# A change to a kernel

A Trainium2 kernel in raw Bass. Each change is traced through the code before it is run; then its result is given, and at the end why.

## The inputs

From the reference program:

~~~python
D_MODEL = 2048
BATCH = 1
SEQ = 256
DEPTH = 1
MIX_WIDTH = D_MODEL
RWKV_WIDTH = MIX_WIDTH // 2
CONV_WIDTH = MIX_WIDTH - RWKV_WIDTH
HEAD_DIM = 64
RWKV_HEADS = RWKV_WIDTH // HEAD_DIM
CONV_GROUPS = CONV_WIDTH // HEAD_DIM
CONV_K = 3
DECAY_LORA = max(32, int(round(1.8 * RWKV_WIDTH ** 0.5 / 32)) * 32)
AAA_LORA = max(32, int(round(1.8 * RWKV_WIDTH ** 0.5 / 32)) * 32)
GATE_LORA = max(32, int(round(0.6 * RWKV_WIDTH ** 0.8 / 32)) * 32)
RWKV_COLS = 3 * RWKV_WIDTH + DECAY_LORA + AAA_LORA + GATE_LORA
CONV_COLS = 3 * CONV_WIDTH
IN_COLS = RWKV_COLS + CONV_COLS
NORM_EPS = 1e-6
GN_EPS = 64e-5
PEER_HEADS = 8
N_KEYS = 128
N_EXPERTS = N_KEYS * N_KEYS
PEER_QUERY_DIM = 256
PEER_HALF = PEER_QUERY_DIM // 2
PEER_TOPK = 16
PEER_TOKEN_BLOCK = 128
kernel_name = 'hybrid_rwkv7_shortconv_peer_layer'
_drawn_inputs = setup_inputs
def setup_inputs(seed: int = 0) -> dict:
    key = jax.random.key(seed)
    ks = jax.random.split(key, 32)
    L, D = DEPTH, D_MODEL
    nrm = lambda k, shape, std: jax.random.normal(k, shape, jnp.float32) * std
    return {
        'x': nrm(ks[0], (BATCH, SEQ, D), 1.0),
        'c': nrm(ks[1], (BATCH, D), 1.0),
        'ada_w': nrm(ks[2], (L, D, 6 * D), 0.5 * D ** -0.5),
        'ada_b': nrm(ks[3], (L, 6 * D), 0.01),
        'pre_mix_w': 1.0 + nrm(ks[4], (L, D), 0.02),
        'post_mix_w': 1.0 + nrm(ks[5], (L, D), 0.02),
        'w_in': nrm(ks[6], (L, D, IN_COLS), D ** -0.5),
        'rwkv_mix': jax.random.uniform(ks[7], (L, RWKV_COLS), jnp.float32),
        'w0': -1.0 + nrm(ks[8], (L, RWKV_WIDTH), 0.5),
        'w_up': nrm(ks[9], (L, DECAY_LORA, RWKV_WIDTH), 0.1),
        'a0': nrm(ks[10], (L, RWKV_WIDTH), 0.1),
        'a_up': nrm(ks[11], (L, AAA_LORA, RWKV_WIDTH), 0.5 * AAA_LORA ** -0.5),
        'g_up': nrm(ks[12], (L, GATE_LORA, RWKV_WIDTH), GATE_LORA ** -0.5),
        'k_k': 0.85 + nrm(ks[13], (L, RWKV_WIDTH), 0.05),
        'k_a': 1.0 + nrm(ks[14], (L, RWKV_WIDTH), 0.05),
        'r_k': nrm(ks[15], (L, RWKV_HEADS, HEAD_DIM), 0.1),
        'ln_x_w': 1.0 + nrm(ks[16], (L, RWKV_WIDTH), 0.02),
        'ln_x_b': nrm(ks[17], (L, RWKV_WIDTH), 0.01),
        'conv_w': nrm(ks[18], (L, CONV_K, CONV_WIDTH), CONV_K ** -0.5),
        'conv_norm_w': 1.0 + nrm(ks[19], (L, CONV_WIDTH), 0.02),
        'w_out': nrm(ks[20], (L, MIX_WIDTH, D), MIX_WIDTH ** -0.5),
        'pre_ffn_w': 1.0 + nrm(ks[21], (L, D), 0.02),
        'post_ffn_w': 1.0 + nrm(ks[22], (L, D), 0.02),
        'w_q': nrm(ks[23], (L, D, PEER_HEADS * PEER_QUERY_DIM), D ** -0.5),
        'sub_keys_1': nrm(ks[24], (L, PEER_HEADS, N_KEYS, PEER_HALF), PEER_HALF ** -0.5),
        'sub_keys_2': nrm(ks[25], (L, PEER_HEADS, N_KEYS, PEER_HALF), PEER_HALF ** -0.5),
        'expert_u': nrm(ks[26], (L, N_EXPERTS, D), D ** -0.5),
        'expert_v': nrm(ks[27], (L, N_EXPERTS, D), (PEER_HEADS * PEER_TOPK) ** -0.5),
    }
def setup_inputs(seed=0):
    import zlib
    import numpy as np
    out = dict(_drawn_inputs(seed))
    spreads = {}
    factors = {'k_k': 2.943, 'ln_x_w': 3.373, 'ln_x_b': 5.758, 'post_ffn_w': 8.0}
    for name, (base, spread) in spreads.items():
        noise = np.random.default_rng([zlib.crc32(name.encode()), seed]).standard_normal(out[name].shape)
        drawn = base * np.exp(spread * noise) if base else spread * noise
        out[name] = __import__('jax').numpy.asarray(drawn.astype(out[name].dtype))
    for name, factor in factors.items():
        out[name] = (out[name] * factor).astype(out[name].dtype)
    return out
~~~

## The kernel

This version passes the check below. Parts that the changes do not touch are left out, as marked.

~~~python
from contextlib import ExitStack
import math
import numpy as np
import concourse.bass as bass
from concourse import mybir
ALU = mybir.AluOpType
ACT = mybir.ActivationFunctionType
AX = mybir.AxisListType
F32 = mybir.dt.float32
I32 = mybir.dt.int32
U32 = mybir.dt.uint32
BF16 = mybir.dt.bfloat16
P = 128
D = 2048
T = 256
TB = T // P
KC = D // P
VECS = 6
VEC_ORDER = (1, 0, 2, 3, 4, 5)
SL = 2048
# ... lines 21 to 25 left out
R, K, V, B, C, X_ = range(6)
# ... lines 27 to 31 left out
CH = 64
# ... lines 33 to 36 left out
HEADS, TOPK, NKEYS = 8, 16, 128
KTOP = HEADS * TOPK
# ... lines 39 to 53 left out
    def __init__(self, sem, names, lead=False):
        self.sem, self.names, self.per = sem, names.split(), len(names.split())
# ... lines 56 to 64 left out
def build_layer(nc, x, cols, ada, w_in, w_tail, lora_up, keys,
                u_dense, u_rows, v_dense, v_rows, out, codes):
    with ExitStack() as ctx:
        arena_size = 53200
        arena = ctx.enter_context(nc.sbuf_tensor("arena", [P, arena_size], F32))
        ps = ctx.enter_context(nc.psum_tensor("ps", [P, 4096], F32))
        top = [0]
        def take(n):
            a = top[0]
            top[0] += n
            assert top[0] <= arena_size, top[0]
            return a
        def view(a, *shape):
            n = int(np.prod(shape))
            v = arena[:, a:a + n]
            if len(shape) == 2:
                v = v.rearrange("p (a b) -> p a b", a=shape[0])
            if len(shape) == 3:
                v = v.rearrange("p (a b c) -> p a b c", a=shape[0], b=shape[1])
            if len(shape) == 4:
                v = v.rearrange("p (a b c d) -> p a b c d", a=shape[0], b=shape[1], c=shape[2])
            return v
        def new(*shape):
            return view(take(int(np.prod(shape))), *shape)
        def sem(name):
            return ctx.enter_context(nc.semaphore(name))
        def bank(b, lo=0, hi=512):
            return ps[:, b * 512 + lo:b * 512 + hi]
# ... lines 93 to 96 left out
            return v.rearrange("p a q t -> p q a t")
        def bank3(b, n):
# ... lines 99 to 104 stand in the diff
        lmask = new(LEVELS, CH)
        bones, bmean = new(P), new(P)
        identc, strict, incl, zeros = new(CH), new(CH), new(CH), new(CH)
        top[0] = max(top[0], front_at + 5 * TB * P)
        cst = new(4)
# ... lines 110 to 114 left out
        sx, bias = new(TB, 4), new(4)
        modt = new(KC)
        ring_at = take(0)
# ... lines 118 to 151 left out
        X, XT, T1 = new(2, 2, CH), new(2, 2, CH), new(2, 2, CH)
# ... lines 153 to 169 left out
        u32 = lambda v: v.bitcast(U32)
        dense_at = arena_size - NKEYS * T
        half_at = [dense_at, dense_at + NKEYS * P]
        dense = view(dense_at, TB, NKEYS // 2, 2 * P).rearrange("p b j (t e) -> p b j t e", e=2)
        top[0] = ring_at
        tile_at = [take(KU * P), take(KU * P)]
        top[0] = max(top[0], ring_at + SL)
        route_at = take(0)
        repl = new(D // 4)
        cand = new(2, TOPK * TOPK)
        v16, i16 = new(2 * 2, TOPK), new(2 * 2, TOPK)
# ... lines 181 to 198 stand in the diff
        tile_at += [take(KU * P), take(KU * P)]
        assert take(0) <= dense_at, (take(0), dense_at)
        u_tile = [view(a, KU, P) for a in tile_at]
        kept_at = [junk_at + GU + n * KU * P for n in range(6)] + [acc_at + n * KU * P for n in range(6)] + [q_at + KC // 4 * T + n * KU * P for n in range(2)]
        kept_at = [kept_at[n] for n in KEPT_ORDER]
# ... lines 204 to 209 stand in the diff
        total = [view(b * GV, GV) for b in range(TB)]
        pick_at = TB * GV
        v_tile_at = [ring_at, pick_at + 5 * P, dense_at - VD, dense_at - 2 * VD]
        assert v_tile_at[1] + VD <= KC * T and v_tile_at[3] >= row_at + (UROWS - 1) * GU
# ... lines 214 to 221 stand in the diff
        gw2, xf = view(half_at[0], D), view(half_at[0] + D, TB, D)
        ff = [view(half_at[0] + (TB + 1) * D, D), view(half_at[1], D)]
        squares = view(half_at[1] + D, D)
        land = [sem(f"slot_landed{s}") for s in range(RING)]
        early_land = [sem(f"early_landed{s}") for s in range(ADA_SLOTS - 2)]
        w_used, ada_used = sem("weight_tile_used"), sem("ada_tile_used")
# ... lines 228 to 244 left out
        pm = Steps(sem("pe_mixing"), "lts lt akt vtr atr btr ktr Xt0 u1 " + " ".join(f"T1_{m}" + " bon" * (m == 1) + f" X{m}" + (f" Xt{m}" if m < LEVELS - 1 else "") for m in range(1, LEVELS)) +
# ... lines 246 to 255 left out
        a2 = Steps(sem("act_output"), "gw1 " + " ".join(f"lnm{b} expm{b} sx{b}0 sx{b}1 sx{b}2 sx{b}3 ln{b} exp{b}" for b in range(TB)) + " " + ACT_H + " rows")
        v2 = Steps(sem("vec_output"), "s2a s2 ga1 " + " ".join(f"sq{b} sb{b} mx{b}0 mx{b}1 mx{b}2 mx{b}3 {'m5 ga2 ' * b}sy{b} sz{b} xn{b}0 xn{b}1" for b in range(TB)) + " " + VEC_H)
        p2 = Steps(sem("pe_output"), "gate1 " + " ".join(f"tr{k}" for k in range(0, KC, 2)) + " rows")
# ... lines 259 to 266 left out
        numbers = sem("numbers_made")
# ... lines 268 to 272 left out
        kept_land = [sem(f"kept_u_tile_landed{s}") for s in range(len(kept_tile))]
        v_tile_land = [sem(f"v_tile_landed{s}") for s in range(len(v_tile))]
# ... lines 275 to 283 stand in the diff
        wT_ps, wT_out = sem("weights_turned"), sem("turned_weights_evacuated")
        pool_w, vec_w = sem("weighted_one_hot_by_pool"), sem("weighted_one_hot_by_vec")
# ... lines 286 to 316 left out
        def _(sp):
# ... lines 318 to 331 left out
            for t in range(3):
                m = WSLOTS + t
                sp.wait_ge(w_used, m - WSLOTS + 1)
# ... lines 335 to 339 left out
            def round_loads(i, last):
# ... lines 341 to 343 left out
                for t in range(8):
                    if t < 6 and not last:
                        sp.wait_ge(w_used, i * 6 + (LORA + 6 + t - WSLOTS + 1))
                        s = (LORA + t) % WSLOTS
                        sp.dma_start(ring[:, s, :], tile_of(w_in, i * 6 + (LORA + 6 + t))).then_inc(land[s], 16)
                    if last and t < 6:
                        sp.wait_ge(w_used, LORA + 6 * PAIRS - WSLOTS + t + 1)
# ... lines 351 to 368 left out
            for n in range(6, 22):
                m = LORA + 6 * PAIRS + n
                sp.wait_ge(w_used, m - WSLOTS + 1)
# ... lines 372 to 378 left out
            sp.wait_ge(w_used, WOUT + 16)
# ... lines 380 to 396 left out
            for q in range(4, 10):
                sp.wait_ge(w_used, WOUT + 16 + 6 + q - 3)
# ... lines 399 to 423 stand in the diff
                    sp.wait_ge(u_dot, last_use(UROWS - 1))
                sp.dma_start(v_tile[j % len(v_tile)], v_dense[j - NKEYS]).then_inc(v_tile_land[j % len(v_tile)], 16)
                piece, at = divmod(j - 4 - NKEYS - (TB + 1) * D // P, 8)
# ... lines 427 to 437 left out
        def _(pool):
# ... lines 439 to 457 left out
            const(nc.gpsimd.affine_select(out=ident, in_=ident, compare_op=ALU.not_equal, fill=1.0, base=0,
                                          pattern=[[-1, P]], channel_multiplier=1))
            for m in range(LEVELS):
# ... lines 461 to 464 left out
                for r in HALVES:
                    after()
                    const(nc.gpsimd.affine_select(out=v[r], in_=v[r], compare_op=ALU.is_ge, fill=0.0, base=0,
                                                  pattern=[[-2 * size, CH // (2 * size)], [0, size]], channel_multiplier=1))
                    after()
                    const(nc.gpsimd.affine_select(out=v[r], in_=v[r], compare_op=ALU.is_ge, fill=0.0, base=size - 1,
                                                  pattern=[[2 * size, CH // (2 * size)], [0, size]], channel_multiplier=-1))
            for r in HALVES:
                for v, op, fill, step in ((identc, ALU.not_equal, 1.0, -1), (strict, ALU.is_gt, 0.0, 1), (incl, ALU.is_ge, 0.0, 1)):
                    after()
                    const(nc.gpsimd.affine_select(out=v[r, :], in_=v[r, :], compare_op=op, fill=fill, base=0,
                                                  pattern=[[step, CH]], channel_multiplier=-step))
# ... lines 477 to 521 left out
            def gather(row, table, b, k, landed):
                nc.gpsimd.indirect_dma_start(
                    out=row, out_offset=None, in_=table[:, :],
                    in_offset=bass.IndirectOffsetOnAxis(ap=i32(idx[:, b, k:k + 1]), axis=0)).then_inc(landed, 16)
            pool.wait_ge(w_used, WOUT + 16 + 2)
            nc.gpsimd.iota(iota, [[1, P]], base=0, channel_multiplier=0, allow_small_or_imprecise_dtypes=True).then_inc(numbers, 1)
            made = [1]
            def number(ins):
                made[0] += 1
# ... lines 531 to 552 stand in the diff
                    return
                if q in (0, P // 4, P // 4 + 1):
                    pool.wait_ge(wT_out, 4 * q // P + 1)
                if q >= len(pick_w):
                    pool.wait_ge(token_ps, q - len(pick_w) + 1)
                for i in pool_tokens(q):
                    t = 4 * q + i
                    last = nc.gpsimd.tensor_scalar(pick_w[q % len(pick_w)][i], iota, idx2T[:, t:t + 1], wT[:, t:t + 1],
# ... lines 561 to 571 left out
            for n in range(TB * KTOP):
                b, k = divmod(n, KTOP)
                if n == 0:
                    for q in range(TB * KTOP - WEIGH_AT, P // 4):
                        weigh(q)
                    pool.wait_ge(tile_ps, NKEYS)
# ... lines 578 to 588 left out
        def _(act):
            act.dma_start(colp, cols).then_inc(cols_in, 16)
# ... lines 591 to 604 left out
            for k in range(KC):
                act.wait_ge(v0.sem, v0.at(f"n{k // EK}"))
                act.wait_ge(a0.sem, a0.at(f"e{k - k % 2}"))
                a0.done(nc.scalar.activation(hT[:, k, :], hT[:, k, :], ACT.Identity,
                                             bias=modc[:, 1, k:k + 1], scale=s1c[:, k:k + 1]), f"h{k}")
            def z_copy(m, dst):
                act.wait_ge(w_used, m + 1)
                nc.scalar.activation(dst, bank(6 + z_bank[0] % 2, 0, T), ACT.Copy).then_inc(z_out, 1)
                z_bank[0] += 1
            def z_copy_first(m, dst):
                act.wait_ge(w_used, m + 1)
                nc.scalar.activation(dst, bank(m, 0, T), ACT.Copy).then_inc(z_out, 1)
# ... lines 617 to 645 left out
            def act_round(i, par, last):
# ... lines 647 to 656 left out
                rows = lambda v: v.rearrange("p a b c -> p (a b) c")
                whole = lambda v: v.rearrange("p a b c -> p (a b c)")
# ... lines 659 to 672 left out
                for m in range(1, LEVELS):
                    copies(f"T1_{m}")
                    act.wait_ge(pm.sem, pm.at(f"X{m}", i))
# ... lines 676 to 716 left out
            def mix_square(g, b):
                if g or b:
                    act.wait_ge(m_sq, 2 * g + b)
                nc.scalar.activation(junk[:, 0:GROUP], bank(OUT_BANKS[g][b]), ACT.Square, accum_out=ss[:, b * 4 + g:b * 4 + g + 1]).then_inc(m_sq, 1)
            for g in range(3):
                act.wait_ge(w_used, WOUT + 4 * (g + 1))
                for b in range(TB):
                    mix_square(g, b)
            for b in range(TB):
                act.wait_ge(w_used, WOUT + 16) if b else act.wait_ge(first_block, 1)
# ... lines 727 to 741 left out
            for k in ACT_K:
                act.wait_ge(p2.sem, p2.at(f"tr{k - k % 2}"))
                a2.done(nc.scalar.activation(h2T[:, k, :], bank(k // 2, k % 2 * T, k % 2 * T + T), ACT.Identity,
                                             bias=modc[:, 3, k:k + 1], scale=s2c[:, k:k + 1]), f"h{k}")
            for g in range(4):
                act.wait_ge(w_used, WOUT + 16 + 4 * (g + 1))
                for h in range(2):
                    nc.scalar.activation(qT[:, 2 * h:2 * h + 2, :], bank3(2 * (g % 2) + h, 2), ACT.Copy).then_inc(q_out, 1)
                if g == 0:
                    act.wait_ge(p2.sem, p2.at("rows"))
                    a2.done(nc.scalar.activation(junk[:, 0:GU], ps[:, 2048:2048 + GU], ACT.Copy), "rows")
                if g == 0:
                    act.wait_ge(stored, 16)
                for b in range(TB):
                    act.wait_ge(sc_ps, 2 * g + b + 1)
                    nc.scalar.activation(scores[b][:, 4 * g:4 * g + 4, :], bank3(4 + 2 * (g % 2) + b, 4), ACT.Copy).then_inc(sc_out, 1)
# ... lines 758 to 774 stand in the diff
                        gv = gate[:, b, g * 2 * TOPK:(g + 1) * 2 * TOPK]
                        nc.scalar.activation(gv, gv, ACT.Exp).then_inc(ar, 1)
                if j == NKEYS - 2:
                    act.wait_ge(idxT_ps, 1)
                    nc.scalar.activation(idx2T, bank(7, 0, T), ACT.Copy).then_inc(idxT_out, 1)
                    one_hot(0)
                nc.scalar.activation(dense[:, :, j // 2, :, j % 2], bank(5 + j % 2, 0, T).rearrange("p (b t) -> p b t", b=TB), ACT.Copy).then_inc(tile_out, 1)
            def by_token(q):
                b, t = divmod(4 * q, P)
# ... lines 784 to 790 stand in the diff
            def gelu(b):
                act.wait_ge(act_done, b + 1)
                nc.scalar.activation(wv[:, b, :], actv[:, b, :], ACT.Gelu).then_inc(gelu_done, 1)
            def square(src, col, to, name):
                fa.done(nc.scalar.activation(to, src, ACT.Square, accum_out=ss[:, col:col + 1]), name)
            def norm(b):
                act.wait_ge(fa.sem, fa.at(f"sums{b}"))
                fa.done(nc.scalar.activation(ss[:, 14 + b:15 + b], ss[:, 8 + b:9 + b], ACT.Identity, bias=ss[:, 12 + b:13 + b]), f"mean{b}")
# ... lines 799 to 819 left out
            for n in range(4):
                half, w = divmod(n, 2)
                act.wait_ge(gw2_ps, half + 1)
                nc.scalar.activation(gate2[:, w, 8 * half:8 * half + 8, :], bank(3 + 4 * w).rearrange("p (k c) -> p k c", c=CH), ACT.Copy).then_inc(gw2_out, 1)
            act.wait_ge(tile_ps, NKEYS + 2 * D // P)
            for b in range(TB):
                act.wait_ge(v_sum, (b + 1) * KTOP)
# ... lines 827 to 832 left out
        def _(pe):
            mm = nc.tensor.matmul
# ... lines 835 to 881 left out
            for m in range(LORA + 3):
# ... lines 883 to 886 left out
                last.then_inc(w_used, 1)
# ... lines 888 to 895 left out
            def first_quarter(n):
# ... lines 897 to 902 left out
                if q == 3:
                    last.then_inc(w_used, 1)
# ... lines 905 to 933 left out
            def out_chunk(g, n):
# ... lines 935 to 937 left out
                if n % KT == KT - 1:
                    last.then_inc(w_used, 1)
            def pe_round(i, par, last_round):
                S = pm
                state = [0]
                def fill(point):
                    while last_round and state[0] < OUT_AT[point]:
# ... lines 945 to 949 left out
                        if state[0] % (TB * KT) == 0:
                            last.then_inc(w_used, 1)
                    while not last_round and state[0] < FILL_AT[point]:
# ... lines 953 to 958 left out
                        if e == 7:
                            last.then_inc(w_used, 1)
# ... lines 961 to 971 left out
                def turned(b, at, t, name):
# ... lines 973 to 997 left out
                for m in range(1, LEVELS):
                    pe.wait_ge(gm.sem, gm.at(f"m{m}", i))
                    pe.wait_ge(am.sem, am.at(f"X{m - 1}", i))
# ... lines 1001 to 1085 left out
            def groups(g, b0):
                for j in range(TILES):
# ... lines 1088 to 1104 left out
                    last.then_inc(w_used, 1)
                    if g and j == 0:
                        score(g - 1)
            def rows(col, banks, first=0):
# ... lines 1109 to 1129 left out
            for b in range(TB):
                for n in range(KC):
                    last = out_block(3, n, b)
                    if b and n % KT == KT - 1:
                        last.then_inc(w_used, 1)
# ... lines 1135 to 1152 left out
            def score(g):
                pe.wait_ge(q_out, 2 * (g + 1))
                if g == 0:
                    pe.wait_ge(keys_in, 16)
                    pe.wait_ge(a2.sem, a2.at("rows"))
# ... lines 1158 to 1167 left out
            for g in range(4):
# ... lines 1169 to 1171 left out
                if g == 0:
                    p2.done(h_rows(0, 2048), "rows")
            score(3)
            pe.wait_ge(sc_out, 2 * 2 + 1)
# ... lines 1176 to 1188 stand in the diff
                    for b in range(TB):
                        last = nc.tensor.transpose(bank(7, b * P, (b + 1) * P), idx2f[:, b, :], ident)
                    last.then_inc(idxT_ps, 1)
                    pe.wait_ge(u_dot, KTOP)
                    pe.wait_ge(numbers, NUMBERS)
# ... lines 1194 to 1198 left out
                for k in range(KU):
                    last = mm(bank(5 + j % 2, 0, T), w[:, k, :], h2T[:, k, :], start=(k == 0), stop=(k == KU - 1))
                last.then_inc(tile_ps, 1)
            def key_rows(q):
# ... lines 1203 to 1221 stand in the diff
                nc.tensor.transpose(bank(1 - b, 3 * P, 4 * P), wv[:, b, :], ident).then_inc(wT_ps, 1)
            def token_weights(q):
# ... lines 1224 to 1226 left out
                pe.wait_ge(turn_out, q + 1)
# ... lines 1228 to 1260 left out
            for j in range(ends):
# ... lines 1262 to 1264 left out
                if j in (D // P - 1, 2 * D // P - 1):
                    half = j // (D // P)
                    if half:
                        pe.wait_ge(gw2_out, 2)
                    rows(gcol[:, 1, :], ((3,), (7,)), half * KC // 2).then_inc(gw2_ps, 1)
# ... lines 1270 to 1276 left out
        def _(dve):
            V = nc.vector
            tt, ts, stt = V.tensor_tensor, V.tensor_scalar, V.scalar_tensor_tensor
# ... lines 1280 to 1327 left out
            for n in range(LORA):
                dve.wait_ge(z_out, n + 1)
                if n == 0:
                    V.memset(zl[:, :, 0:1], 0.0).then_inc(zl_zero, 1)
# ... lines 1332 to 1343 left out
            rows = lambda v: v.rearrange("p a b c -> p (a b) c")
# ... lines 1345 to 1383 left out
            def reduce_half(h, i):
                dve.wait_ge(mod_sum, i + h)
                V.tensor_reduce(modt[:, h * KC // 2:(h + 1) * KC // 2], ps[:, 1024:2048].rearrange("p (a b) -> p a b", b=P),
                                AX.X, ALU.add).then_inc(mod_red, 1)
# ... lines 1388 to 1393 left out
            def vec_round(i, par, last):
# ... lines 1395 to 1458 left out
                if par and not last:
                    reduce_half(1, i)
                    dve.wait_ge(mod_red, i + 3)
                    V.tensor_copy(mod_row(i), modt).then_inc(mod_out, 1)
# ... lines 1463 to 1520 left out
            def r(ins):
                nr[0] += 1
                return ins.then_inc(vr, 1)
            def settle():
                dve.wait_ge(vr, nr[0])
# ... lines 1526 to 1537 left out
            def route(b, g, between=lambda: None):
# ... lines 1539 to 1558 left out
                tt(gb, topv[:, :, :], topv[:, :, 0:1].broadcast_to([P, 2, TOPK]), ALU.subtract).then_inc(gates, 1)
                own = slice(g * 2 * TOPK, (g + 1) * 2 * TOPK)
                for half, sel, dst in ((0, hi_f, idx1f), (1, lo_f, idx2f)):
                    for h in range(2):
                        r(tt(eq[:, h * TOPK:(h + 1) * TOPK, :], wide(sel[:, h, :]), deep(iota16), ALU.is_equal))
                    settle()
                    for h in range(2):
                        e = eq[:, h * TOPK:(h + 1) * TOPK, :]
                        r(tt(e, e, deep(i16[:, 2 * h + half, :]), ALU.mult))
                    between()
                    settle()
# ... lines 1570 to 1602 stand in the diff
                r(V.tensor_reduce(gsum, gb, AX.X, ALU.add))
                settle()
                r(V.reciprocal(grec, gsum))
                settle()
                r(tt(gb, gb, grec.rearrange("p (a b) -> p a b", b=1).broadcast_to([P, HEADS, TOPK]), ALU.mult))
                settle()
            def dots(lo, hi):
                for n in range(lo, hi):
                    b, k = divmod(n, KTOP)
                    if n == EARLY:
                        dve.wait_ge(h_ps, 1)
                    row = u_row[n % UROWS]
                    dve.wait_ge(u_land[n % UROWS], 16 * (n // UROWS + 1))
                    h = junk[:, 0:GU] if n < EARLY else ps[:, b * GU:(b + 1) * GU]
# ... lines 1617 to 1626 stand in the diff
            dve.wait_ge(a2.sem, a2.at("rows"))
            ndot, calls = [0], [0]
            def some_dots():
                calls[0] += 1
                if calls[0] % 14 % 4 != 3:
                    dots(ndot[0], ndot[0] + 2)
# ... lines 1633 to 1645 stand in the diff
                dve.wait_ge(valT_ps, b + 1)
                tt(actv[:, b, :], bank(1 - b, 2 * P, 3 * P), actv[:, b, :], ALU.add).then_inc(act_done, 1)
# ... lines 1648 to 1650 left out
            def keep_weights(b):
                dve.wait_ge(wT_ps, b + 1)
                V.tensor_copy(wT[:, b * P:(b + 1) * P], bank(1 - b, 3 * P, 4 * P)).then_inc(wT_out, 1)
# ... lines 1654 to 1664 left out
            def add_row():
# ... lines 1666 to 1669 left out
                if k == 0:
                    dve.wait_ge(wv_done, b + 1)
                    ts(total[b], row, w, None, ALU.mult).then_inc(v_sum, 1)
                else:
                    dve.wait_ge(v_sum, n)
                    stt(total[b], row, w, total[b], ALU.mult, ALU.add).then_inc(v_sum, 1)
                nsum[0] += 1
            def gate_sums_of(b):
                dve.wait_ge(fa.sem, fa.at(f"sums{b}"))
                tt(in_groups(ff[b][:, 0:VD]), sums(b), in_groups(gw2[:, 0:VD]), ALU.mult).then_inc(gated, 1)
            def gate_total(b):
                dve.wait_ge(v_sum, (b + 1) * KTOP)
                tt(ff[b][:, VD:], total[b], gw2[:, VD:], ALU.mult).then_inc(gated, 1)
            def finish(b):
# ... lines 1684 to 1686 left out
                for c in OUT_COLS:
                    stt(xf[:, b, c], ff[b][:, c], rstd[:, 12 + b:13 + b], xf[:, b, c], ALU.mult, ALU.add).then_inc(fin_v, 1)
# ... lines 1689 to 1713 left out
            while nsum[0] < TB * KTOP:
                if nsum[0] == KTOP + P // 2:
                    dve.wait_ge(tile_ps, NKEYS + (TB + 2) * D // P)
# ... lines 1717 to 1719 left out
            gate_total(1)
            for b in range(TB):
# ... lines 1722 to 1728 stand in the diff
OUT_AT = dict(atr=1, ktr=2, Xt0=3, T1_1=4, X1=5, Xt1=6, T1_2=7, X2=8, Xt2=9, T1_3=10, X3=11, Xt3=12, T1_4=13, X4=14, Xt4=15, T1_5=16, X5=17,
              qp=18, f=19, s2=20, s3=21, y=23, wa=26, end=28)
OUT_NEXT = 3
TILES_AT = {"T1_1": 0, "T1_2": 1, "T1_3": 1, "T1_4": 2, "T1_5": 2, "qp": 3, "f": 3, "y": 4, "wa": 4, "end": 6}
KU = 7
GU = D - KU * P
UROWS = 6
VROWS = 7
VG = 368
VD = 3 * VG
GV = D - VD
# ... lines 1740 to 1746 stand in the diff
LAG = 5
WEIGH_AT = 232
OUT_COLS = (slice(0, VD), slice(VD, D))
# ... lines 1750 to 1756 stand in the diff
    return 1 if q < P // 4 - LAG else 5 + q % 2 if q < P // 4 else 2 + q % 3
def token_before(q):
    if q < P // 4 - LAG:
        return q
    if q < P // 4:
        return q - 1 if q >= P // 4 - LAG + 2 else 0
    return q - 2 if q >= P // 4 + 3 else 0
def kernel(x, c, ada_w, ada_b, pre_mix_w, post_mix_w, w_in, rwkv_mix, w0, w_up, a0, a_up, g_up, k_k, k_a, r_k,
# ... lines 1765 to 1801 left out
    arrays = {
# ... lines 1803 to 1805 left out
        "u_dense": eu[:, :KU * P].reshape(NKEYS, NKEYS, KU, P).transpose(1, 3, 2, 0).reshape(NKEYS, P, KU * NKEYS),
        "u_rows": eu[:, KU * P:],
        "v_dense": ev[:, :VD].reshape(NKEYS, NKEYS, VD), "v_rows": ev[:, VD:],
    }
    nc = bacc.Bacc("TRN2", target_bir_lowering=False, num_devices=1)
    ins, aps = {}, []
    for name, a in arrays.items():
# ... lines 1813 to 1819 stand in the diff
~~~

## The check

Each version is built for the chip and then run in the instruction-level simulator with its race detector on. The run must end, and the outputs must be finite and agree with the reference within bounds. A version can fail by a data race, a semaphore race, a deadlock, NaN or inf, wrong values, a read of memory that it has not written, or a refusal by the build. The simulator fills memory that was never written with NaN and refuses most reads of bytes that still belong to an earlier tile.

## Change 1, to the kernel above

~~~diff
--- before.py
+++ after.py
@@ -99,6 +99,7 @@
             return bank(b).rearrange("p (a b) -> p a b", a=n)
         hT = new(KC, T)
         h2T = hT
+        NCOL_AT = take(0)
         colp = new(NCOL)
         ident, ones = new(P), new(P)
         front_at = take(0)
@@ -181,18 +182,18 @@
         iu = new(2 * 2, TOPK)
         topv, pos, hi_u, lo_u, hi_f, lo_f = (new(2, TOPK) for _ in range(6))
         hot = [view(route_at + n * 4 * P, 4, P) for n in range(2)]
-        code = [colp[:, 0:2 * P].bitcast(BF16), view(route_at + 8 * P, 2 * P).bitcast(BF16)]
         assert route_at + 10 * P <= take(0)
         eq = new(2 * TOPK, TOPK)
-        iota, one_minus = new(P), new(1)
+        iota = new(P)
         iota16 = iota[:, 0:TOPK]
         gsum, grec = new(HEADS), new(HEADS)
         idx = new(TB, KTOP)
         idx2T = new(T)
         actv, wv = new(TB, KTOP), new(TB, KTOP)
-        digit_at = [take(0) - TB * KTOP, take(2 * KTOP)]
-        digits = [view(a, 2 * KTOP).bitcast(BF16).rearrange("p (t k) -> p t k", t=4) for a in digit_at]
-        code_w = [ones[:, n * KTOP // 2:(n + 1) * KTOP // 2].bitcast(BF16) for n in range(2)]
+        digit_at = take(2 * KTOP) - TB * KTOP
+        digits = view(digit_at, 4 * KTOP).bitcast(BF16).rearrange("p (d s k) -> p d s k", d=4, s=2)
+        code_at = [route_at + 8 * P, digit_at + TB * KTOP]
+        code = [view(a, 2 * KTOP).bitcast(BF16).rearrange("p (g k) -> p g k", g=CG) for a in code_at]
         assert take(0) <= ring_at + 3 * SL
         row_at = take(0)
         u_row = [new(GU) for _ in range(UROWS)]
@@ -204,6 +205,9 @@
         assert acc_at + 6 * KU * P <= half_at[1] - D and max(kept_at) + KU * P <= arena_size - D
         assert all(a >= half_at[a >= half_at[1]] + (j + 2) // 2 * 2 * P for a, j in zip(kept_at, KEPT))
         kept_tile = [view(a, KU, P) for a in kept_at]
+        table_at = [ring_at + 2 * KU * P, NCOL_AT]
+        first_w, second_w = (view(a, 2 * P).bitcast(BF16).rearrange("p (t k) -> p t k", t=4) for a in table_at)
+        assert table_at[0] + 2 * P <= ring_at + SL and ring_at + VD <= table_at[0]
         gate, idx1f, idx2f = (view(front_at + n * TB * KTOP, TB, KTOP) for n in range(3))
         val1T, wT = (view(front_at + (3 + n) * TB * KTOP, T) for n in range(2))
         q_slot = [ring[:, 7, :], view(yT_at, D), view(yT_at + D, D), gw1]
@@ -214,8 +218,8 @@
         v_tile = [view(a, VD) for a in v_tile_at]
         v_row = [view(row_at + (n + UROWS - 1) % VROWS * GV, GV) for n in range(VROWS)]
         assert row_at + VROWS * GV <= v_tile_at[3]
-        spare = ring_at + 2 * KU * P
-        assert ring_at + VD <= spare and spare + 2 * P <= ring_at + SL
+        spare = v_tile_at[1] + VD
+        assert spare + 2 * P <= KC * T
         pick_w = [[eq[:, 8 * i:8 * (i + 1), :].rearrange("p a b -> p (a b)") for i in range(4)],
                   [view(pick_at + i * P, P) for i in range(4)],
                   [idx1f[:, 0, :], view(pick_at + 4 * P, P), view(spare, P), view(spare + P, P)]]
@@ -275,9 +279,9 @@
         tile_ps, tile_out = sem("u_tile_product"), sem("u_tile_evacuated")
         idxT_ps, idxT_out = sem("second_keys_turned"), sem("second_keys_evacuated")
         spread, hot_out = sem("first_keys_spread"), sem("one_hot_ready")
-        digits_made, digits_saved = sem("first_key_digits_made"), sem("first_key_digits_saved")
-        code_land = [sem(f"first_key_code_landed{n}") for n in range(4)]
-        code_zero = sem("code_tile_zeroed")
+        digits_made, digits_saved = sem("key_digits_made"), sem("key_digits_saved")
+        code_land = [sem(f"key_codes_landed{n}") for n in range(len(code))]
+        code_one = sem("code_row_of_ones")
         y_ps, picked_out = sem("key_rows_ready"), sem("products_picked")
         valT_ps = sem("picked_products_turned")
         turned, turn_out = sem("one_hot_turned"), sem("turned_one_hot_evacuated")
@@ -399,25 +403,25 @@
                 query_tile(q)
                 if 5 <= q < 9:
                     product_tile(q - 5)
-            def code_tile(q):
-                b, t = divmod(4 * q, P)
-                if q == 0:
-                    sp.wait_ge(code_zero, 2)
+            def code_tile(m):
+                b, t = divmod(m * 4 * CG, P)
+                if m == 0:
                     sp.wait_ge(digits_saved, 16 * TB)
-                if q >= 4 and q % 2 == 0:
-                    sp.wait_ge(spread, q - 2)
-                rows = code[q // 2 % 2][4 * (q % 2):4 * (q % 2) + 4, :]
-                sp.dma_start(rows.rearrange("r (t k) -> r t k", t=4), codes[b, t:t + 4].rearrange("t r k -> r t k")).then_inc(code_land[q % 4], 16)
+                if m < len(code):
+                    sp.wait_ge(code_one, m + 1)
+                else:
+                    sp.wait_ge(turned, CG * (m - 1))
+                sp.dma_start(code[m % len(code)][0:32], codes[b, t:t + 4 * CG].rearrange("(g t) r k -> (t r) g k", t=4)).then_inc(code_land[m % len(code)], 16)
             loaded = [j for j in range(NKEYS) if j not in KEPT]
             for n, j in enumerate(loaded):
                 if n >= len(u_tile):
                     sp.wait_ge(tile_ps, loaded[n - len(u_tile)] + 1)
                     product_tile(j)
                 if j == NKEYS - 5:
-                    for q in range(4):
-                        code_tile(q)
-            for q in range(4, T // 4):
-                code_tile(q)
+                    for m in range(len(code)):
+                        code_tile(m)
+            for m in range(len(code), T // 4 // CG):
+                code_tile(m)
             for j in range(NKEYS, 2 * NKEYS):
                 sp.wait_ge(tile_ps, max(j - 3, NKEYS))
                 if j == NKEYS + 3:
@@ -531,22 +535,37 @@
                 ins.then_inc(numbers, 1)
             def settled():
                 pool.wait_ge(numbers, made[0])
-            high, low, coded, part = (view(a, P) for a in (digit_at[0], digit_at[0] + P, digit_at[1], digit_at[1] + P))
-            number(nc.gpsimd.iota(high, [[2, 8], [0, 16]], base=0, channel_multiplier=0, allow_small_or_imprecise_dtypes=True))
-            number(nc.gpsimd.iota(low, [[0, 8], [2, 16]], base=0, channel_multiplier=0, allow_small_or_imprecise_dtypes=True))
-            nc.gpsimd.memset(colp[:, 0:2 * P], 0.0).then_inc(code_zero, 1)
-            for n in range(2):
+            high, low, squares_high, squares_low = (val1T[:, 0:P], val1T[:, P:2 * P], wT[:, 0:P], wT[:, P:2 * P])
+            coded, part = view(digit_at - 4 * P, 4, P), view(digit_at, 4, P)
+            by_four = lambda v: v.rearrange("p (a b) -> p a b", a=1).broadcast_to([v.shape[0], 4, P])
+            number(nc.gpsimd.iota(high, [[2, 8], [0, 16]], base=-7, channel_multiplier=0, allow_small_or_imprecise_dtypes=True))
+            number(nc.gpsimd.iota(low, [[0, 8], [2, 16]], base=-15, channel_multiplier=0, allow_small_or_imprecise_dtypes=True))
+            settled()
+            number(nc.gpsimd.tensor_tensor(squares_high, high, high, ALU.mult))
+            number(nc.gpsimd.tensor_tensor(squares_low, low, low, ALU.mult))
+            settled()
+            number(nc.gpsimd.tensor_tensor(squares_high, squares_high, squares_low, ALU.add))
+            settled()
+            number(nc.gpsimd.tensor_scalar(squares_low, squares_high, -0.25, 1.0, ALU.mult, ALU.add))
+            number(nc.gpsimd.tensor_scalar(squares_high, squares_high, -0.25, None, ALU.mult))
+            for n, (table, bias_row) in enumerate(((first_w, squares_low), (second_w, squares_high))):
                 settled()
-                number(nc.gpsimd.affine_select(out=coded, in_=high, compare_op=ALU.is_equal, fill=0.0, base=-4 * n, pattern=[[0, P]], channel_multiplier=1))
-                number(nc.gpsimd.affine_select(out=part, in_=low, compare_op=ALU.is_equal, fill=0.0, base=-4 * n - 2, pattern=[[0, P]], channel_multiplier=1))
+                number(nc.gpsimd.affine_select(out=coded, in_=by_four(high), compare_op=ALU.is_equal, fill=0.0, base=-4 * n, pattern=[[-8, 4], [0, P]], channel_multiplier=1))
+                number(nc.gpsimd.affine_select(out=part, in_=by_four(low), compare_op=ALU.is_equal, fill=0.0, base=-4 * n - 2, pattern=[[-8, 4], [0, P]], channel_multiplier=1))
                 settled()
                 number(nc.gpsimd.tensor_tensor(coded, coded, part, ALU.add))
                 for r in (1, 3):
                     settled()
-                    number(nc.gpsimd.affine_select(out=coded, in_=coded, compare_op=ALU.not_equal, fill=-1.0, base=-4 * n - r, pattern=[[0, P]], channel_multiplier=1))
+                    number(nc.gpsimd.affine_select(out=coded, in_=coded, compare_op=ALU.not_equal, fill=-1.0, base=-4 * n - r, pattern=[[-8, 4], [0, P]], channel_multiplier=1))
                 settled()
-                number(nc.gpsimd.tensor_copy(code_w[n], coded))
+                number(nc.gpsimd.tensor_copy(coded[32:33], by_four(bias_row[32:33])))
+                settled()
+                if n:
+                    number(nc.gpsimd.tensor_scalar(coded, coded, FAR, None, ALU.mult))
+                    settled()
+                number(nc.gpsimd.tensor_copy(table, coded))
             assert made[0] == NUMBERS
+            settled()
             pool.wait_ge(w_used, WOUT + 16 + 5)
             def weigh(q):
                 if not pool_tokens(q):
@@ -758,17 +777,18 @@
             def one_hot(q):
                 act.wait_ge(spread, q + 1)
                 if q >= 2:
-                    act.wait_ge(turned, q - 1)
-                nc.scalar.activation(hot[q % 2].rearrange("p a b -> p (a b)"), bank(0), ACT.Relu, bias=one_minus).then_inc(hot_out, 1)
+                    act.wait_ge(y_ps, q - 1)
+                nc.scalar.activation(hot[q % 2].rearrange("p a b -> p (a b)"), bank(0), ACT.Relu, bias=cst[:, 3:4]).then_inc(hot_out, 1)
             for j in range(NKEYS):
                 act.wait_ge(tile_ps, j + 1)
                 if j == (junk_at - half_at[1]) // (2 * P) * 2:
                     act.wait_ge(u_dot, EARLY)
+                if j in (NKEYS // 2, NKEYS - D // P):
+                    b = j // (NKEYS - D // P)
+                    act.wait_ge(digits_made, b + 1)
+                    act.dma_start(codes[b], digits.rearrange("p d s k -> p (d s) k")).then_inc(digits_saved, 16)
                 if j == NKEYS - D // P:
                     act.wait_ge(picked, 8)
-                    act.wait_ge(digits_made, TB)
-                    for b in range(TB):
-                        act.dma_start(codes[b], digits[b]).then_inc(digits_saved, 16)
                     for c in range(2 * 4):
                         b, g = divmod(c, 4)
                         act.wait_ge(gates, c + 1)
@@ -784,7 +804,7 @@
                 return dense[:, b, :, t:t + 4, :]
             def keep_turned(q):
                 act.wait_ge(turned, q + 1)
-                nc.scalar.activation(by_token(q), bank(7).rearrange("p (t k e) -> p k t e", t=4, e=2), ACT.Copy).then_inc(turn_out, 1)
+                nc.scalar.activation(by_token(q), bank(7).rearrange("p (t k e) -> p k t e", t=4, e=2), ACT.Relu, bias=cst[:, 3:4]).then_inc(turn_out, 1)
             def keep_weights(q):
                 act.wait_ge(token_ps, q + 1)
                 nc.scalar.activation(by_token(q), bank(token_bank(q)).rearrange("p (t k e) -> p k t e", t=4, e=2), ACT.Copy).then_inc(token_out, 1)
@@ -1176,13 +1196,16 @@
             h_rows(0, 0)
             h_rows(1, GU).then_inc(h_ps, 1)
             pe.wait_ge(sc_out, 2 * 4)
+            def code_of(q):
+                return code[q // CG % len(code)][0:33, q % CG, :]
             def spread_keys(q):
-                if q % 2 == 0:
-                    for n in range(2):
-                        pe.wait_ge(code_land[(q + n) % 4], 16 * (q // 4 + 1))
+                if q % CG == 0:
+                    pe.wait_ge(code_land[q // CG % len(code)], 16 * (q // CG // len(code) + 1))
                 if q:
                     pe.wait_ge(hot_out, q)
-                mm(bank(0), code_w[q % 2], code[q // 2 % 2], start=True, stop=True).then_inc(spread, 1)
+                for i in range(4):
+                    last = mm(bank(0, i * P, (i + 1) * P), first_w[0:33, i, :], code_of(q), start=True, stop=True)
+                last.then_inc(spread, 1)
             for j in range(NKEYS):
                 if j == NKEYS - 3:
                     pe.wait_ge(picked, 2 * 4)
@@ -1203,19 +1226,18 @@
                 if q < 2:
                     pe.wait_ge(tile_out, NKEYS)
                 else:
-                    pe.wait_ge(picked_out, 4 * (q - 1))
+                    pe.wait_ge(picked_out, q - 1)
+                mm(bank3(5 + q % 2, 4), code_of(q), second_w[0:33], start=True, stop=False)
                 pe.wait_ge(hot_out, q + 1)
                 for i in range(4):
                     b, t = divmod(4 * q + i, P)
-                    last = mm(bank(5 + q % 2, i * P, (i + 1) * P), hot[q % 2][:, i, :], dense[:, b, :, t, :], start=True, stop=True)
+                    last = mm(bank(5 + q % 2, i * P, (i + 1) * P), hot[q % 2][:, i, :], dense[:, b, :, t, :], start=False, stop=True)
                 last.then_inc(y_ps, 1)
             def turn_one_hot(q):
                 pe.wait_ge(turn_out, q) if q else pe.wait_ge(idxT_out, 1)
-                for i in range(4):
-                    last = nc.tensor.transpose(bank(7, i * P, (i + 1) * P), hot[q % 2][:, i, :], ident)
-                last.then_inc(turned, 1)
+                mm(bank3(7, 4), code_of(q), first_w[0:33], start=True, stop=True).then_inc(turned, 1)
             def turn_products(b):
-                pe.wait_ge(picked_out, (b + 1) * P)
+                pe.wait_ge(picked_out, (b + 1) * P // 4)
                 nc.tensor.transpose(bank(1 - b, 2 * P, 3 * P), val1T[:, b * P:(b + 1) * P], ident).then_inc(valT_ps, 1)
             def turn_weights(b):
                 pe.wait_ge(wv_done, b + 1)
@@ -1570,33 +1592,30 @@
                     r(V.tensor_reduce(dst[:, b, own], eq[:, :, :], AX.X, ALU.add))
                     settle()
                 stt(i32(idx[:, b, own]), idx1f[:, b, own], float(NKEYS), idx2f[:, b, own], ALU.mult, ALU.add).then_inc(picked, 1)
-            def make_bias():
-                dve.wait_ge(numbers, NUMBERS)
-                a, b = (eq[:, 8 * n:8 * n + 8, :].rearrange("p a b -> p (a b)") for n in range(2))
-                h, l = (view(digit_at[0] + n * P, P) for n in range(2))
-                r(tt(a, h, h, ALU.mult))
-                r(tt(b, l, l, ALU.mult))
-                settle()
-                r(tt(a, a, b, ALU.add))
-                settle()
-                r(stt(b, a, -0.25, ident, ALU.mult, ALU.mult, accum_out=one_minus))
-                settle()
-                r(ts(one_minus, one_minus, 1.0, None, ALU.add))
-                settle()
             def make_digits(b):
                 dve.wait_ge(picked, 4 * (b + 1))
-                hu, lu, hf, lf = (eq[:, 8 * n:8 * n + 8, :].rearrange("p a b -> p (a b)") for n in range(4))
-                r(ts(u32(hu), u32(idx[:, b, :]), 11, None, ALU.logical_shift_right))
-                r(ts(u32(lu), u32(idx[:, b, :]), 7, 15, ALU.logical_shift_right, ALU.bitwise_and))
+                whole, part = eq.rearrange("p (d k) j -> p d (k j)", d=4), repl.rearrange("p (d k) -> p d k", d=4)
+                for d, (shift, mask) in enumerate(((11, None), (7, 15), (4, 7), (None, 15))):
+                    o, v = u32(whole[:, d, :]), u32(idx[:, b, :])
+                    if mask is None:
+                        r(ts(o, v, shift, None, ALU.logical_shift_right))
+                    elif shift is None:
+                        r(ts(o, v, mask, None, ALU.bitwise_and))
+                    else:
+                        r(ts(o, v, shift, mask, ALU.logical_shift_right, ALU.bitwise_and))
                 settle()
-                r(V.tensor_copy(hf, u32(hu)))
-                r(V.tensor_copy(lf, u32(lu)))
+                r(V.tensor_copy(part, u32(whole)))
                 settle()
-                r(V.tensor_copy(digits[b][:, 0, :], hf))
-                r(tt(digits[b][:, 1, :], hf, hf, ALU.mult))
-                r(V.tensor_copy(digits[b][:, 2, :], lf))
+                for n, middle in enumerate((3.5, 7.5)):
+                    half = part.rearrange("p (a n) k -> p n a k", n=2)[:, n, :, :]
+                    r(ts(half, half, middle, None, ALU.subtract))
                 settle()
-                tt(digits[b][:, 3, :], lf, lf, ALU.mult).then_inc(digits_made, 1)
+                if b:
+                    dve.wait_ge(digits_saved, 16)
+                else:
+                    dve.wait_ge(numbers, NUMBERS)
+                r(V.tensor_copy(digits[:, :, 0, :], part))
+                tt(digits[:, :, 1, :], part, part, ALU.mult).then_inc(digits_made, 1)
             def gate_sums(b):
                 dve.wait_ge(ar, 4 * (b + 1))
                 gb = gate[:, b, :].rearrange("p (h k) -> p h k", h=HEADS)
@@ -1617,10 +1636,7 @@
                     stt(row, row, 1.0, h, ALU.mult, ALU.mult, accum_out=actv[:, b, k:k + 1]).then_inc(u_dot, 1)
             def pick(q):
                 dve.wait_ge(y_ps, q + 1)
-                for i in range(4):
-                    t = 4 * q + i
-                    keyed = bank(5 + q % 2, i * P, (i + 1) * P)
-                    stt(keyed, iota, idx2T[:, t:t + 1], keyed, ALU.is_equal, ALU.mult, accum_out=val1T[:, t:t + 1]).then_inc(picked_out, 1)
+                V.tensor_reduce(val1T[:, 4 * q:4 * q + 4], bank3(5 + q % 2, 4), AX.X, ALU.max).then_inc(picked_out, 1)
             dve.wait_ge(w_used, WOUT + 16 + 2)
             dve.wait_ge(numbers, 1)
             route(0, 0)
@@ -1633,13 +1649,14 @@
                     ndot[0] += 2
             for c in range(1, 8):
                 route(c // 4, c % 4, some_dots)
-                if c == 3:
-                    make_bias()
                 if c % 4 == 3:
                     make_digits(c // 4)
             settle()
-            V.memset(view(route_at + 8 * P, 2 * P), 0.0).then_inc(code_zero, 1)
-            dots(ndot[0], LATE)
+            V.memset(code[0][32:33], 1.0).then_inc(code_one, 1)
+            dots(ndot[0], LATE - 12)
+            dve.wait_ge(digits_saved, 16 * TB)
+            V.memset(code[1][32:33], 1.0).then_inc(code_one, 1)
+            dots(LATE - 12, LATE)
             ndot[0] = LATE
             def activations(b):
                 dve.wait_ge(u_dot, NROWS if b else KTOP)
@@ -1722,7 +1739,9 @@
                 gate_sums_of(b)
                 finish(b)
 NCONST = 54
-NUMBERS = 15
+NUMBERS = 23
+FAR = 2.0 ** 100
+CG = 4
 WOUT = LORA + 6 * PAIRS
 FILL_AT = dict(atr=2, ktr=4, Xt0=5, T1_1=6, X1=7, Xt1=9, T1_2=10, X2=11, Xt2=13, T1_3=14, X3=15, Xt3=17, T1_4=18, X4=19, Xt4=21, T1_5=22, X5=24,
                qp=26, f=28, s2=30, s3=32, y=34, wa=38, end=48)
@@ -1740,7 +1759,7 @@
 EARLY = 48
 NROWS = TB * KTOP
 LATE = 202
-NO_DOT = (0, 3, 6, 9, 12, 15, 18, 21, 24, 27)
+NO_DOT = (0, 4, 8, 12, 16, 20, 24, 28, 62, 63)
 KEPT = tuple(18 + 6 * n for n in range(14))
 EARLY_KEPT = {8: 2, 10: 3, 12: 4, 14: 5, 16: 12, 18: 13}
 KEPT_ORDER = (0, 1, 2, 3, 6, 4, 7, 5, 8, 9, 10, 12, 11, 13)
@@ -1750,7 +1769,7 @@
 def last_use(s):
     return NROWS - (NROWS - 1 - s) % UROWS
 def pool_tokens(q):
-    return (2, 3) if q < P // 4 - LAG - 1 else (3,) if q < P // 4 or q % 3 else ()
+    return (2, 3) if q < P // 4 - LAG - 1 and q % 2 else (3,) if q < P // 4 or q % 3 else ()
 def pool_groups(q):
     return sum(1 for n in range(q + 1) if pool_tokens(n))
 def token_bank(q):
@@ -1813,7 +1832,7 @@
         ins["in_" + name] = np.ascontiguousarray(a)
         aps.append(nc.dram_tensor("in_" + name, a.shape, F32, kind="ExternalInput").ap())
     out = nc.dram_tensor("out_0", (T, D), F32, kind="ExternalOutput").ap()
-    codes = nc.dram_tensor("first_key_codes", (TB, P, 4, KTOP), BF16).ap()
+    codes = nc.dram_tensor("key_codes", (TB, P, 8, KTOP), BF16).ap()
     build_layer(nc, *aps, out, codes)
     r = run(nc, [ins], core_ids=[0])
     return r.results[0]["out_0"].reshape(1, T, D)
~~~

### Trace

1. The hunks, in order.
   - `NCOL_AT` names the address of `colp`.
   - `one_minus` goes. `digits` becomes one buffer over `wv` plus 256 words, and `code` becomes two tiles of four token groups.
   - `first_w` lies at `ring_at + 2*KU*P`, and `second_w` at `NCOL_AT`.
   - `spare` moves into the `h2T` region.
   - `code_zero` becomes `code_one`, and `code_land` shrinks to 2 semaphores.
   - SP issues 16 code DMAs of 32 rows each.
   - Pool builds the tables in `val1T`, `wT` and `digit_at - 4*P`.
   - ACT saves digits at j = 64 and 112, and uses `cst[:, 3:4]` as Relu bias.
   - PE spreads, turns and masks with K = 33 matmuls in banks 0, 7 and 5/6.
   - DVE makes four digits and picks by max.
   - `NUMBERS` is 23, `CG` is 4, `FAR` is 2^100; `NO_DOT` and `pool_tokens` change; the DRAM tensor has 8 rows.

2. Algebra of the tables. Partition 8i+4n holds 2h-7, the next row -1, then 2l-15, then -1, and row 32 the bias. With centred digits the sum is -(d-h)^2-(e-l)^2, plus 1 for `first_w`. The largest bias magnitude is 68.5 and the largest digit square 56.25. Both fit eight significant bits, so bf16 is exact. Multiplying by 2^100 is exact and in range. The match contributes 0 and every other key at most -2^100, so `ALU.max` returns the product.

3. Count of `numbers`: iota 1, two iotas 3, squares 5, sum 6, two scalings 8. Table n=0 adds 2+1+2+1+1 = 7, giving 15. Table n=1 adds 8, giving 23. This equals `NUMBERS`.

4. Does the key bank accumulate correctly? `mm(bank3(5 + q % 2, 4), ..., start=True, stop=False)` writes all 512 columns, then four matmuls add with `start=False`. The Trainium skill's PSUM page says a matmul without `first_mm` adds where the bit is set; the first matmul set all these bits. Closed for these bits.

5. Code tiles. `codes[b, t:t+16]` with `(g t) r k -> (t r) g k` gives 32 rows by 4 by 128, matching `code[..][0:32]`. Tile m=2 waits `turned` 4, tile 15 waits 56. Tile m-2 serves groups 4m-8 to 4m-5, whose last turn makes `turned` 4(m-1). The call order of `key_rows` against `turn_one_hot` is left out, but the old `one_hot` relied on `turned` as the last reader of `hot`, which places it after `key_rows`.

6. Does Pool's `coded` damage live data? It spans `digit_at - 512` to `digit_at`, which is `idx2T` and `actv`. DVE dots write `actv` through `accum_out` from route 1 on. Every dot waits for `u_land`, fed by `gather`, which is defined immediately before the printed table code. The gathers themselves therefore come after `settled()` on the same queue. Every build write is complete before the first row can land. Closed, and `part` in the digit area is covered by DVE's wait for `NUMBERS`.

7. `digits` is reused. ACT sends b=0 at j=64; DVE for b=1 waits `digits_saved` 16. The second DMA needs `digits_made` 2, so no increment of it can meet that wait. `code[1]` overlays the second half of `digits`, and its row 32 is set after `digits_saved` 32. SP waits for both 32 and `code_one` 2. SP can stall at j=123 until 190 dots are done, while ACT at j=112 needs only `tile_ps` 113, so this forms no cycle.

8. `spare`: `pick_at` = 2*944 = 1888, `v_tile_at[1]` = 2528, `spare` = 3632, end 3888, under 4096. `second_w` sits in the first 256 words of `colp`, which the old Pool code zeroed in the same stage.

9. Is the place of `first_w` free when written? `table_at[0]` is `ring_at + 1792`, and 256 words end exactly at `ring_at + SL`: the tail of ring slot 0. Its writer is `number(nc.gpsimd.tensor_copy(table, coded))` at n=0. The last foreign wait before it is `pool.wait_ge(w_used, WOUT + 16 + 2)`; everything after waits on Pool's own `numbers`.

10. Who else uses slot 0? `round_loads` places tile `i*6 + LORA+6+t` in slot `(LORA + t) % WSLOTS`, the same for every i, so `WSLOTS` divides 6. The loop `for n in range(6, 22)` loads tiles up to WOUT+21 with wait `m - WSLOTS + 1`, hence six query tiles beyond the sixteen output tiles. The remaining ten use `q_slot`: `range(4, 10)` waits WOUT+16+6+q-3. So `WSLOTS` is 6.

11. `LORA`: the first six tiles plus `for t in range(3)` must reach LORA+6, so `LORA` = 3. This agrees with 288 low-rank columns in tiles of 128. With 1024 channels in 64-wide heads, `PAIRS` is 8, so WOUT = 51. Query tile 0 is m=67, slot 1; tiles 1 to 4 take slots 2 to 5; query tile 5 is m=72, slot 0. The lines choosing the slot for those loads are left out, but the printed waits agree: routing in slots 1 and 2 waits WOUT+18, Pool's later `WOUT + 16 + 5` frees slots 3 to 5, and u tile 0 in slot 0 loads at q=5 after WOUT+24.

12. Slot 0 therefore holds query tile 5 until `w_used` reaches WOUT+22. Its load waits WOUT+16-6+5+1 = WOUT+16, so the DMA may be in flight when Pool starts at WOUT+18. A query tile is 2048 words per partition, the whole slot. Pool's copy overwrites words 1792 to 2047, with no wait for PE's four intervening tiles or for that DMA's landing.

13. Can an indirect order save it? Pool's chain from numbers 1 to 15 waits only for Pool. The `WOUT + 16 + 5` wait comes after the copy, and is itself one tile short of 22. The Trainium skill's overview states that engines run in parallel and synchronise only through semaphores. The old `spare` in this place was written by `weigh` at the token-weight stage, and the old `code_w` lay in `ones`, outside the ring. The suspicion stands.

14. Remaining point: the value of `cst[:, 3]` is set in lines left out. It must be 0, and the printed lines do not settle it. That would be met later than the conflict on slot 0.

15. Weighing: the unordered Pool write against query tile 5's DMA write and PE reads comes first and exists on every schedule, because no semaphore joins them. Depending on timing it would also corrupt queries or the table, but the race detector should report the access itself. The forecast is a data race on SBUF in ring slot 0.

Verdict before the run: it fails with a data race (chance of passing: 8 in 100).

### Result

The version failed with a data race.

~~~text
RaceCondition: Single-core race (core 0)
WRITE(arena) without proper synchronization with prior op WRITE(arena) that updates slot_landed0 to 224, but this WRITE only waited on slot_landed0 >= 208. The prior op is SDMA packets on HWDGE queue of SP (qSPDynamicHW) engines 0,1,2,3,4,5,6,7,8,9,10,11,12,13,14,15 (#190 on engine 0).
Prior Instruction I-552 :  SP DMACopy wait:S[weight_tile_used]>=67 out=[dt.float32@arena_set+6212:[[53200, 128], [1, 2048]]] in=[dt.float32@in_w_tail_set+5505024:[[2048, 128], [1, 2048]]] queue=qSPDynamicHW mode=Copy oob_is_err=True cce_op=AluOpType.bypass single_packet=False ant_dge_precooked=True  update:S[slot_landed0]+=16
Current Instruction I-1466 :  PL TensorCopy wait:S[numbers_made]>=14 out=[dt.bfloat16@arena_set+16008:[[106400, 128], [1, 512]]] in=[dt.float32@arena_set+10580:[[53200, 128], [1, 512]]]  update:S[numbers_made]++1
~~~

## Why change 1 failed

Another version passed the same check. Against the failing version:

~~~diff
--- before.py
+++ after.py
@@ -548,7 +548,7 @@
             settled()
             number(nc.gpsimd.tensor_scalar(squares_low, squares_high, -0.25, 1.0, ALU.mult, ALU.add))
             number(nc.gpsimd.tensor_scalar(squares_high, squares_high, -0.25, None, ALU.mult))
-            for n, (table, bias_row) in enumerate(((first_w, squares_low), (second_w, squares_high))):
+            for n, table, bias_row in ((1, second_w, squares_high), (0, first_w, squares_low)):
                 settled()
                 number(nc.gpsimd.affine_select(out=coded, in_=by_four(high), compare_op=ALU.is_equal, fill=0.0, base=-4 * n, pattern=[[-8, 4], [0, P]], channel_multiplier=1))
                 number(nc.gpsimd.affine_select(out=part, in_=by_four(low), compare_op=ALU.is_equal, fill=0.0, base=-4 * n - 2, pattern=[[-8, 4], [0, P]], channel_multiplier=1))
@@ -563,6 +563,8 @@
                 if n:
                     number(nc.gpsimd.tensor_scalar(coded, coded, FAR, None, ALU.mult))
                     settled()
+                if not n:
+                    pool.wait_ge(w_used, WOUT + 16 + 6)
                 number(nc.gpsimd.tensor_copy(table, coded))
             assert made[0] == NUMBERS
             settled()
@@ -1231,7 +1233,7 @@
                 pe.wait_ge(hot_out, q + 1)
                 for i in range(4):
                     b, t = divmod(4 * q + i, P)
-                    last = mm(bank(5 + q % 2, i * P, (i + 1) * P), hot[q % 2][:, i, :], dense[:, b, :, t, :], start=False, stop=True)
+                    last = mm(bank(5 + q % 2, i * P, (i + 1) * P), hot[q % 2][:, i, :], dense[:, b, :, t, :], start=False, stop=(i == 3))
                 last.then_inc(y_ps, 1)
             def turn_one_hot(q):
                 pe.wait_ge(turn_out, q) if q else pe.wait_ge(idxT_out, 1)
~~~

The message pairs SP's DMA I-552 with Pool's TensorCopy I-1466, two writes to the arena. I-552 fills words 6212 to 8259, one ring slot. I-1466 writes bf16 element 16008, which is word 8004 = 6212 + 1792, for 256 words: `first_w` at `ring_at + 2 * KU * P`.

The DMA loads query tile 5. With WOUT = 51 its index is 72, and its wait is 72 - 6 + 1 = 67, as printed. Its landing brings `slot_landed0` to 224. Pool's only printed outside wait before the copy is `pool.wait_ge(w_used, WOUT + 16 + 2)`, i.e. 69, and after it `numbers` >= 14. Neither implies that landing; the checker had 208.

In the passing kernel this address was `spare`, part of `pick_w`; Pool wrote it only in `weigh`, behind `WOUT + 16 + 5` and `wT_out`.

The repair's `pool.wait_ge(w_used, WOUT + 16 + 6)` is 73, so PE has finished tile 5 and hence its data had landed. This cures the race. The loop order only lets `second_w` be built before that wait. The changed `stop` flag touches neither of the two instructions in the message.

The rule comes from the message and the Trainium skill's overview: engines run in parallel and only semaphores order them. A chip could be harmed: a late DMA replaces the table, or Pool spoils words 1792 to 2047 of the query tile before PE reads them. Chip: not run.

The trace in hindsight. The forecast was right. Step 12 decided it, with steps 9 to 11 and 13: same slot, same wait of 67, same copy at `numbers` 14. The message names only the write against the DMA; the clash with PE's reads is sound but unreported.

Step 7 is false where it says "ACT at j=112 needs only `tile_ps` 113". The code there also waits `digits_made` 2, `picked` 8 and `gates`. None of these needs the 190 dots, so no cycle follows.

Step 5 rested on the left-out call order of `key_rows` and `turn_one_hot`. Steps 10 and 11 inferred six slots without the slot lines; the message's addresses and wait confirm them. Step 14's doubt over `cst[:, 3:4]` is settled for the simulator by the other version, which keeps that use.

To carry over. When a table is moved into a slot of a ring that DMAs refill, find the last tile loaded into that slot and check that the table's writer waits for that tile's last use, not merely for the start of the stage.
